# A change to a kernel

A Trainium2 kernel in raw Bass. Each change is traced through the code before it is run; then its result is given, and at the end why.

## The inputs

From the reference program:

~~~python
D_MODEL = 1024
BATCH = 1
SEQ = 512
DEPTH = 1
DEC_BATCH = 1
DEC_SEQ = 32
PAST_LEN = 512
CHUNK = 64
GDN_HEADS = 8
GDN_DK = 128
GDN_DV = 128
GDN_DIM = GDN_HEADS * GDN_DK
GDN_VDIM = GDN_HEADS * GDN_DV
QKV_DIM = 2 * GDN_DIM + GDN_VDIM
CONV_W = 4
LRU_WIDTH = D_MODEL
LRU_BLOCKS = 8
LRU_BW = LRU_WIDTH // LRU_BLOCKS
LRU_C = 8.0
V_END = QKV_DIM
Z_END = V_END + GDN_VDIM
B_END = Z_END + GDN_HEADS
A_END = B_END + GDN_HEADS
LX_END = A_END + LRU_WIDTH
IN_DIM = LX_END + LRU_WIDTH
MIX_DIM = GDN_VDIM + LRU_WIDTH
N_EXPERTS = 64
TOP_K = 8
N_GROUPS = 8
TOPK_GROUPS = 4
EXPERT_FF = 256
SHARED_FF = 256
ROUTED_SCALE = 2.5
MOE_BLOCK = 128
DN_ALPHA = (2.0 * DEPTH) ** 0.25
DN_BETA = (8.0 * DEPTH) ** -0.25
LN_EPS = 1e-5
RMS_EPS = 1e-6
kernel_name = 'hybrid_gdn_rglru_moe_stream_step'
~~~

The reference program's inputs, by name, type and shape:

~~~text
x_prompt: float32 [1, 512, 1024]
x_sample: float32 [1, 32, 1024]
state_gdn_conv: float32 [1, 1, 3, 3072]
state_gdn: float32 [1, 1, 8, 128, 128]
state_lru_conv: float32 [1, 1, 3, 1024]
state_lru: float32 [1, 1, 1024]
w_in: float32 [1, 1024, 6160]
gdn_conv_w: float32 [1, 4, 3072]
gdn_a_log: float32 [1, 8]
gdn_dt_bias: float32 [1, 8]
gdn_norm_w: float32 [1, 128]
lru_conv_w: float32 [1, 4, 1024]
lru_conv_b: float32 [1, 1024]
lru_wa: float32 [1, 8, 128, 128]
lru_ba: float32 [1, 1024]
lru_wx: float32 [1, 8, 128, 128]
lru_bx: float32 [1, 1024]
lru_lambda: float32 [1, 1024]
w_out: float32 [1, 2048, 1024]
ln1_g: float32 [1, 1024]
ln1_b: float32 [1, 1024]
router_w: float32 [1, 1024, 64]
router_bias: float32 [1, 64]
exp_w_gate: float32 [1, 64, 1024, 256]
exp_w_up: float32 [1, 64, 1024, 256]
exp_w_down: float32 [1, 64, 256, 1024]
sh_w_gate: float32 [1, 1024, 256]
sh_w_up: float32 [1, 1024, 256]
sh_w_down: float32 [1, 256, 1024]
ln2_g: float32 [1, 1024]
ln2_b: float32 [1, 1024]
~~~

## The kernel

This version passes the check below. Parts that the changes do not touch are left out, as marked.

~~~python
import functools
from contextlib import ExitStack
import numpy as np
import concourse.bass as bass
from concourse import mybir
F32 = mybir.dt.float32
BF16 = mybir.dt.bfloat16
I32 = mybir.dt.int32
U32 = mybir.dt.uint32
F32R = mybir.dt.float32r
ALU = mybir.AluOpType
ACT = mybir.ActivationFunctionType
AX = mybir.AxisListType
P = 128
D = 1024
SEQ = 512
DEC = 32
H = 8
DC = D // P
TILES = SEQ // P
# ... lines 21 to 27 left out
TW = S0 + DEC + 1
HALF = TW // 2
RW = TW + GAP
NE = 64
TOPK = 8
# ... lines 33 to 35 left out
FF = 256
FC = FF // P
# ... lines 38 to 42 left out
ALPHA = 2.0 ** 0.25
# ... lines 44 to 58 stand in the diff
                  ("dt", H), ("a_log", H), ("norm_w", 1), ("route_b", NE)):
    PARAMS[_name] = (_at, _n)
# ... lines 61 to 63 left out
    def __init__(self, engine, sem, base=0):
        self.engine, self.sem, self.n, self.base = engine, sem, 0, base
# ... lines 66 to 71 left out
    def link(self, instruction):
        self.done(instruction).wait()
class Views:
    def __init__(self, tile, table):
        self.tile, self.table = tile, table
    def __call__(self, name, *dims):
        at, n = self.table[name]
        view = self.tile[:, at:at + n]
        if dims:
            names = [f"d{i}" for i in range(len(dims))]
            view = view.rearrange(f"p ({' '.join(names)}) -> p {' '.join(names)}", **dict(zip(names, dims)))
        return view
# ... lines 84 to 97 left out
class Memory:
    def __init__(self, nc, ctx):
# ... lines 100 to 106 stand in the diff
        self.cleared = ctx.enter_context(nc.semaphore("table_cleared"))
        self.bank = [ctx.enter_context(nc.psum_tensor(f"bank{i}", [P, 512], F32)) for i in range(8)]
    def sbuf(self, ctx, name, words, dt=F32):
        return ctx.enter_context(self.nc.sbuf_tensor(name, [P, words], dt))
    def mixed_rows(self, ctx):
        self.zt = self.sbuf(ctx, "zt", DC * TW)
        self.lru = self.sbuf(ctx, "lru", DC * TW)
# ... lines 114 to 119 stand in the diff
        self.w_gu = [self.carve(self.wide, i * W_GU, W_GU) for i in range(RAW)]
        self.w_dn = [self.carve(tile, at, FC, D) for tile, at in
# ... lines 122 to 126 left out
    def carve(self, tile, at, *dims):
        n = int(np.prod(dims))
        view = tile[:, at:at + n]
        if len(dims) > 1:
            names = [f"d{i}" for i in range(len(dims))]
            view = view.rearrange(f"p ({' '.join(names)}) -> p {' '.join(names)}", **dict(zip(names, dims)))
        return view
def projection_stage(nc, mem, dram):
    with ExitStack() as ctx:
        def sem(name):
            return ctx.enter_context(nc.semaphore(name))
        C, PR = mem.consts, mem.params
        carve = mem.carve
        def take(name, *dims, dt=F32):
            return carve(mem.sbuf(ctx, name, int(np.prod(dims)), dt), 0, *dims)
# ... lines 142 to 150 left out
        zt = carve(mem.zt, 0, DC, TW)
        x_t, mult = zt, zt
        lru = carve(mem.lru, 0, DC, TW)
# ... lines 154 to 159 left out
        w_ba = carve(small, 0, DC, 2 * H)
# ... lines 161 to 177 left out
        s_g, s_gs, s_gread = sem("log_decay_ready"), sem("decay_summed"), sem("decay_exp_ready")
# ... lines 179 to 181 left out
        s_gelu = sem("lru_gates_ready")
# ... lines 183 to 188 stand in the diff
        block = ctx.enter_context(nc.Block())
        @block.sync
        def _(sp):
# ... lines 192 to 198 left out
            sp.dma_start(w_ba, dram["w_ba"]).then_inc(s_wba, 16)
            for half in range(2):
                ks = slice(4 * half, 4 * half + 4)
                sp.dma_start(x_t[:, ks, :], dram["x_t"][:, ks, :]).then_inc(s_x[half], 16)
# ... lines 203 to 208 stand in the diff
            sp.wait_ge(s_empty, 1)
            table = dram["slots"].rearrange("(c p e) w -> c p (e w)", p=P, e=NE)
            for chunk in range(TILES + 1):
                sp.dma_start(table[chunk], mem.ids[:, :]).then_inc(mem.cleared, 16)
# ... lines 213 to 216 left out
            sp.dma_start(dram["lru_last"], last_h).then_inc(s_out, 16)
# ... lines 218 to 223 stand in the diff
            pool.memset(empty[:, :, 2:4], 0.0).then_inc(s_empty, 1)
# ... lines 225 to 278 left out
                    nc.tensor.matmul(mem.bank[5][:, 0:n_d], C("tri"), g_.rearrange("p t h -> p (t h)"),
                                     start=True, stop=True)
                    nc.tensor.matmul(mem.bank[6][:, 0:n_d], C("ones"), g_.rearrange("p t h -> p (t h)"),
                                     start=True, stop=True).then_inc(s_gs, 1)
# ... lines 283 to 304 left out
            def gate(b):
                act.wait_ge(s_gate, b + 1)
                for m, out in enumerate((t_r, t_i)):
                    for half, part in enumerate(halves(out[:, b, :])):
                        last = nc.scalar.activation(part, mem.bank[4 + 2 * m + half][:, 0:HALF], ACT.Tanh,
                                                    bias=gate_half[:, m * DC + b:m * DC + b + 1], scale=0.5)
                last.then_inc(s_gateread, 1)
                act.wait_ge(s_gateread, b + 1)
                nc.scalar.activation(mult[:, b, :], t_r[:, b, :], ACT.Tanh, bias=c_neg[:, b:b + 1],
                                     scale=c_neg[:, b:b + 1])
                nc.scalar.activation(t_r[:, b, :], t_r[:, b, :], ACT.Exp, bias=c_lru[:, b:b + 1],
                                     scale=c_lru[:, b:b + 1]).then_inc(s_a, 1)
# ... lines 317 to 498 left out
def delta_rule_stage(nc, mem, dram, spent):
    with ExitStack() as ctx:
        def sem(name):
            return ctx.enter_context(nc.semaphore(name))
        C, PR = mem.consts, mem.params
        carve = mem.carve
        work = mem.sbuf(ctx, "delta_work", 22 * H * P)
        qkv = carve(mem.qkv, 0, NQ, TW)
        zt = carve(mem.zt, 0, DC, TW)
# ... lines 508 to 556 left out
        tiles = token_tiles()
# ... lines 558 to 565 left out
                    last = nc.tensor.matmul(mem.bank[6][0:w, j:j + 1], squares[:, j, 0:w], C("ones")[:, 0:1],
                                            start=True, stop=True)
                last.then_inc(s_ss, 1)
            def columns(t):
                _, at, w, _, _ = tiles[t]
                return [qkv[:, 8 * i:8 * i + 8, at:at + w] for i in range(3)]
# ... lines 572 to 584 left out
                    nc.tensor.matmul(in_bank(4 + g, w, w), C("ones")[0:w, 0:w], rg[0:w, hs, 0:w], start=True, stop=False)
# ... lines 586 to 611 left out
                            last = nc.tensor.transpose(out, left, C("ident")[0:w, 0:w])
# ... lines 613 to 625 left out
                            last = nc.tensor.transpose(out, left, C("ident")[0:w, 0:w])
# ... lines 627 to 786 left out
        def _(pool):
            pool.sem_clear(spent)
            def scale_masks(t, *of):
                _, _, w, levels, _ = tiles[t]
                pool.wait_ge(s_norm, t + 1)
                for level in of:
                    if level >= levels:
                        break
# ... lines 795 to 801 stand in the diff
# ... lines 802 to 810 left out
            def log_decays(t):
# ... lines 812 to 814 left out
                pool.tensor_tensor(rg[0:w, :, 0:w], C("tri")[0:w, 0:w].unsqueeze(1).to_broadcast([w, H, w]),
                                   g_[0:w, t, :].unsqueeze(2).to_broadcast([w, H, w]), ALU.mult).then_inc(s_rg, 1)
# ... lines 817 to 830 left out
        def _(dve):
# ... lines 832 to 935 left out
            def gate(t):
                _, at, w, _, _ = tiles[t]
                for g, hs in groups:
                    dve.wait_ge(s_ot, 2 * t + g + 1)
                    nc.vector.scalar_tensor_tensor(zt[:, hs, at:at + w], in_bank(6 + g, P, w), PR("norm_w"),
                                                   zt[:, hs, at:at + w], ALU.mult, ALU.mult).then_inc(s_otr, 1)
# ... lines 942 to 948 stand in the diff
# ... lines 949 to 975 left out
def load_expert(sp, mem, dram, b):
    i = b % RAW
    expert = dram["w_exp"][b]
    sp.dma_start(mem.w_gu[i], expert[:, 0:W_GU]).then_inc(mem.gu_loaded[i], 16)
    sp.dma_start(mem.w_dn[i], expert[:, W_GU:W_EXP].rearrange("p (c n) -> p c n", c=FC)).then_inc(mem.dn_loaded[i], 16)
# ... lines 981 to 984 left out
class Routing:
    def __init__(self, mem):
# ... lines 987 to 993 stand in the diff
        self.ids = mem.carve(mem.ids, 0, NE, 4)
        self.extra_expert, self.extra_chunk = (take(P).bitcast(I32) for _ in range(2))
        self.n_extra = take(2).bitcast(I32)
        self.count, self.n, self.upto, self.first, self.begun = (take(NE) for _ in range(5))
        self.over = take(NE, TILES)
        self.extra_col = take(2)
def layer_norm(nc, steps, x, stats, gain, bias):
    for i in range(2):
        last = nc.vector.bn_stats(stats[:, 6 * i:6 * i + 6], x[:, 512 * i:512 * i + 512])
    steps.link(last)
    steps.link(nc.vector.bn_aggr(stats[:, 12:14], stats[:, 0:12]))
    steps.done(nc.vector.scalar_tensor_tensor(x, x, stats[:, 12:13], gain, ALU.subtract, ALU.mult))
# ... lines 1006 to 1012 stand in the diff
            return ctx.enter_context(nc.semaphore(name))
        C, PR = mem.consts, mem.params
# ... lines 1015 to 1022 stand in the diff
            nonlocal at
            view = carve(work, at, *dims)
            at += int(np.prod(dims))
# ... lines 1026 to 1034 stand in the diff
        expert, weight, rank = take(TOPK), take(TOPK), take(TOPK)
        hot, hot_s = take(TOPK, NE), take(TOPK, NE)
# ... lines 1037 to 1040 left out
        before_b, ones_b = (ctx.enter_context(nc.sbuf_tensor(n, [P, P], BF16)) for n in ("before_bf16", "ones_bf16"))
# ... lines 1042 to 1051 stand in the diff
        s_extra, s_extra_row, s_v = sem("extra_blocks"), sem("extra_blocks_rows"), sem("mix_vector_steps")
# ... lines 1053 to 1214 stand in the diff
            nc.vector.tensor_copy(before_b[:, :], C("before"))
# ... lines 1216 to 1225 stand in the diff
                for n in range(NG):
# ... lines 1227 to 1249 left out
                nc.vector.tensor_copy(route.chosen[0:w, t, :], ma).then_inc(s_sel, 1)
# ... lines 1251 to 1253 left out
                steps.link(nc.vector.tensor_reduce(total[0:w, 0:1], weight[0:w], AX.X, ALU.add))
# ... lines 1255 to 1299 stand in the diff
                steps.link(nc.vector.tensor_tensor_scan(out=r.upto, data0=C("ones")[:, 0:NE], data1=r.n, initial=0.0,
                                                        op0=ALU.mult, op1=ALU.add))
                nc.vector.tensor_copy(r.n_extra[0:1, 0:1], r.upto[0:1, NE - 1:NE])
                steps.link(nc.vector.tensor_tensor(r.first, r.upto, r.n, ALU.subtract))
                steps.link(nc.vector.tensor_scalar(r.n, r.upto, C("row"), None, ALU.is_le))
                steps.link(nc.vector.tensor_reduce(r.extra_col[:, 0:1], r.n, AX.X, ALU.add))
                steps.link(nc.vector.tensor_scalar(r.extra_col[:, 0:1], r.extra_col[:, 0:1], NE - 1.0, None, ALU.min))
                steps.link(nc.vector.tensor_scalar(r.begun, r.first, C("row"), None, ALU.is_le))
                steps.link(nc.vector.tensor_tensor(r.begun, r.begun, r.first, ALU.mult))
                steps.link(nc.vector.tensor_reduce(r.extra_col[:, 1:2], r.begun, AX.X, ALU.max))
                steps.link(nc.vector.scalar_tensor_tensor(r.extra_col[:, 1:2], C("row"), 1.0, r.extra_col[:, 1:2],
                                                          ALU.add, ALU.subtract))
                nc.vector.tensor_scalar(r.extra_col[:, 1:2], r.extra_col[:, 1:2], float(TILES), None, ALU.min)\
# ... lines 1313 to 1341 stand in the diff
                                            in_=entry[0:w, t, j, :], in_offset=None, bounds_check=RANKS * NE - 1,
                                            oob_is_err=False).then_inc(s_listed, 16)
            pool.wait_ge(s_listed, 16 * TOPK * (TILES + 1))
            pool.dma_start(mem.ids[:, :], dram["slots"].rearrange("(c p e) w -> c p (e w)", p=P, e=NE)[0])\
# ... lines 1346 to 1352 stand in the diff
def expert_stage(nc, mem, dram, route):
    with ExitStack() as ctx:
        def sem(name):
            return ctx.enter_context(nc.semaphore(name))
        C = mem.consts
        carve = mem.carve
        def take(name, *dims, dt=F32):
            return carve(mem.sbuf(ctx, name, int(np.prod(dims)), dt), 0, *dims)
        w_gu, w_dn = mem.w_gu, mem.w_dn
# ... lines 1362 to 1366 left out
        act_g, hidden = (carve(mem.zt, D * ROWS + FF * i, FF) for i in range(2))
        hidden_t = carve(mem.zt, D * ROWS + 2 * FF, FC, P)
        y = [carve(mem.lru, D * i, D) for i in range(2)]
        x_t = carve(mem.lru, 2 * D, DC, P)
# ... lines 1371 to 1378 left out
        s_gu, s_g, s_hid, s_hdt, s_hdr = (sem("up_ready"), sem("gate_ready"), sem("hidden_ready"),
                                          sem("hidden_transposed"), sem("hidden_t_ready"))
# ... lines 1381 to 1469 left out
                        last = nc.tensor.transpose(mem.bank[h][:, P * k:P * k + P], rows[b % ROWS][:, at:at + P], C("ident"))
# ... lines 1471 to 1485 left out
            def transpose_hidden(b):
                pe.wait_ge(s_hid, b + 1)
                if b:
                    pe.wait_ge(s_hdr, b)
                for c in range(FC):
                    last = nc.tensor.transpose(mem.bank[6][:, P * c:P * c + P], hidden[:, P * c:P * c + P], C("ident"))
                last.then_inc(s_hdt, 1)
# ... lines 1493 to 1517 left out
                        last = nc.tensor.transpose(mem.bank[h][:, P * k:P * k + P], rows[0][:, at:at + P], C("ident"))
# ... lines 1519 to 1528 left out
                    last = nc.tensor.transpose(mem.bank[6][:, P * c:P * c + P], hidden[:, P * c:P * c + P], C("ident"))
# ... lines 1530 to 1649 left out
        def sem(name):
            return ctx.enter_context(nc.semaphore(name))
        def take(name, *dims):
            return mem.carve(mem.sbuf(ctx, name, int(np.prod(dims))), 0, *dims)
        C = mem.consts
# ... lines 1655 to 1658 left out
        stats = [take(f"stats{i}", 32) for i in range(2)]
        s_ln = sem("norm_loaded")
        s_acc = [sem("residual_loaded_0"), sem("residual_loaded_1")]
# ... lines 1662 to 1667 left out
        tiles = token_tiles()
# ... lines 1669 to 1703 left out
                        last = nc.tensor.matmul(mem.bank[2 * i + n][0:w, :], C("ident")[0:w, 0:w],
                                                got[i][0:w, j, 512 * n:512 * n + 512],
                                                start=(j == 0), stop=(j == BY_TENSOR - 1))
# ... lines 1707 to 1759 left out
def build(nc, dram):
    with ExitStack() as ctx:
        dram = dict(dram, h1=nc.dram_tensor("h1_rows", (T, D), F32, kind="Internal").ap(),
                    residual=nc.dram_tensor("residual_rows", (T, D), F32, kind="Internal").ap(),
                    slots=nc.dram_tensor("slot_table", (RANKS * NE, 4), U32, kind="Internal").ap(),
                    expert_rows=nc.dram_tensor("expert_rows", (T * TOPK, D), F32, kind="Internal").ap())
        mem = Memory(nc, ctx)
        route = Routing(mem)
        with ExitStack() as front:
# ... lines 1769 to 1774 left out
            mixing_stage(nc, mem, dram, route, spent)
# ... lines 1776 to 1785 stand in the diff
    put("before", p < q)
    put("ones", 1.0)
    put("masks", np.concatenate([((p >> l) % 2 == 1) & ((q >> l) == (p >> l) - 1) for l in range(LEVELS)], 1))
    put("future", np.where(q < p, -BIG, 0.0))
    put("experts", np.arange(NE)[None, :])
    t = np.arange(TILES + 1)[None, :]
    put("valid", (p + P * t) < T)
    put("row", p)
    put("ln_eps", LN_EPS)
    put("over", P * t)
    entries = np.zeros((P, TILES + 1, TOPK, 4))
    token = (p + P * t)[:, :, None]
# ... lines 1798 to 1804 stand in the diff
    x = {k: np.asarray(v) for k, v in inputs.items()}
# ... lines 1806 to 1809 left out
    both = np.concatenate([x["x_prompt"][0], x["x_sample"][0]])
    x_t = np.zeros((P, DC, TW), np.float32)
# ... lines 1812 to 1817 left out
    w_in = order.reshape(DC, P, NCH, P).transpose(2, 1, 0, 3)
    w_ba = w[:, z_end:lx].reshape(DC, P, 2 * H).transpose(1, 0, 2)
# ... lines 1820 to 1822 left out
    params = np.concatenate([
# ... lines 1824 to 1831 left out
    w_gu = np.stack([x["exp_w_gate"][0], x["exp_w_up"][0]], 2).reshape(NE, DC, P, 2 * FF).transpose(0, 2, 1, 3)
    w_dn = x["exp_w_down"][0].reshape(NE, FC, P, D).transpose(0, 2, 1, 3)
    w_exp = np.concatenate([w_gu.reshape(NE, P, -1), w_dn.reshape(NE, P, -1)], 2)
# ... lines 1835 to 1844 stand in the diff
    ins = {k: np.ascontiguousarray(v) for k, v in ins.items()}
# ... lines 1846 to 1849 left out
    dram = {}
    for name, a in ins.items():
        dram[name] = nc.dram_tensor(f"in_{name}", a.shape, mybir.dt.from_np(a.dtype), kind="ExternalInput").ap()
    for name, shape in outs.items():
        dram[name] = nc.dram_tensor(f"out_{name}", shape, F32, kind="ExternalOutput").ap()
    build(nc, dram)
    got = run_bass_kernel_spmd(nc, [{f"in_{k}": v for k, v in ins.items()}], core_ids=[0]).results[0]
    y, tails, states, last = (got[f"out_{n}"] for n in outs)
# ... lines 1858 to 1864 left out
~~~

## The check

Each version is built for the chip and then run in the instruction-level simulator with its race detector on. The run must end, and the outputs must be finite and agree with the reference within bounds. A version can fail by a data race, a semaphore race, a deadlock, NaN or inf, wrong values, a read of memory that it has not written, or a refusal by the build. The simulator fills memory that was never written with NaN and refuses most reads of bytes that still belong to an earlier tile.

## Change 1, to the kernel above

~~~diff
--- before.py
+++ after.py
@@ -44,15 +44,17 @@
 LN_EPS = 1e-5
 RMS_EPS = 1e-6
 BIG = 1e30
+ROUTING = 2 * P + 2 + 5 * NE + NE * TILES + 2
 LEVELS = 7
 CONSTS = {}
 _at = 0
-for _name, _n in (("ident", P), ("tri", P), ("before", P), ("ones", P), ("masks", LEVELS * P), ("future", P),
-                  ("experts", NE), ("valid", TILES + 1), ("row", 1), ("ln_eps", 1), ("over", TILES + 1),
+for _name, _n in (("ident", P), ("tri", P), ("before", P), ("ones", P), ("experts", NE), ("valid", TILES + 1), ("row", 1), ("ln_eps", 1), ("over", TILES + 1),
                   ("entries", (TILES + 1) * TOPK * 4)):
     CONSTS[_name] = (_at, _n)
     _at += _n
 N_CONSTS = _at
+DELTA_CONSTS = {"masks": (0, LEVELS * P), "future": (LEVELS * P, P)}
+N_DELTA_CONSTS = (LEVELS + 1) * P
 PARAMS = {}
 _at = 0
 for _name, _n in (("conv_w", 4 * 32), ("conv_b", 32), ("hist", 3 * 32), ("h0", DC), ("lam", DC), ("gate_b", 2 * DC),
@@ -100,7 +102,7 @@
         self.nc, self.ctx = nc, ctx
         self.consts = Views(self.sbuf(ctx, "consts", N_CONSTS), CONSTS)
         self.params = Views(self.sbuf(ctx, "params", N_PARAMS), PARAMS)
-        self.states = self.sbuf(ctx, "states", 2 * H * P)
+        self.routing = self.sbuf(ctx, "routing", ROUTING)
         self.chosen = self.sbuf(ctx, "chosen", (TILES + 1) * NE, BF16)
         self.passed = ctx.enter_context(nc.semaphore("waits_passed"))
         self.ids = self.sbuf(ctx, "slot_ids", NE * 4, U32)
@@ -114,6 +116,8 @@
     def delta_inputs(self, ctx):
         self.qkv = self.sbuf(ctx, "qkv", NQ * TW)
         self.decay = self.sbuf(ctx, "decay", 8 * (TILES + 1) * H)
+        self.states = self.sbuf(ctx, "states", 2 * H * P)
+        self.delta_consts = Views(self.sbuf(ctx, "delta_consts", N_DELTA_CONSTS), DELTA_CONSTS)
     def shared_weights(self, ctx):
         self.wide = self.sbuf(ctx, "wide", 2 * DC * D)
         self.last_down = self.sbuf(ctx, "last_down", FC * D)
@@ -183,6 +187,7 @@
         s_lru, s_lru_out, s_last = sem("channels_scanned"), sem("lru_outputs_ready"), sem("last_rows_ready")
         s_v = sem("vector_steps")
         s_out = sem("outputs_stored")
+        s_delta_consts = sem("delta_consts_loaded")
         s_empty = sem("empty_entries_ready")
         spent = range(s_const.num, s_empty.num + 1)
         empty = mem.ids[:, :].bitcast(F32).rearrange("p (e c) -> p e c", c=4)
@@ -203,6 +208,7 @@
             load(1, 1, True)
             sp.dma_start(mem.consts.tile[:, :], dram["consts"]).then_inc(s_const, 16)
             sp.dma_start(mem.params.tile[:, :], dram["params"]).then_inc(s_const, 16)
+            sp.dma_start(mem.delta_consts.tile[:, :], dram["delta_consts"]).then_inc(s_delta_consts, 16)
             load(2, 0)
             load(3, 1)
             sp.dma_start(gates, dram["gates"]).then_inc(s_gates, 16)
@@ -218,6 +224,7 @@
             sp.wait_ge(s_conv, 32)
             sp.dma_start(dram["tails"], tails[:, :, :]).then_inc(s_out, 16)
             sp.wait_ge(s_out, 32)
+            sp.wait_ge(s_delta_consts, 16)
         @block.gpsimd
         def _(pool):
             pool.memset(empty[:, :, 0:2], NO_ROW)
@@ -795,7 +802,7 @@
                     if mask_steps(t, level) > 2:
                         pool.wait_ge(s_p, inverse_steps(t, level - 2, 1) if level >= 2 else
                                      inverse_steps(t - 1, tiles[t - 1][3] - (2 - level), 1))
-                    mask = C("masks")[0:w, P * level:P * level + w]
+                    mask = mem.delta_consts("masks")[0:w, P * level:P * level + w]
                     pool.tensor_tensor(row_mask[mask_steps(t, level) % 2][0:w, :, 0:w], mask.unsqueeze(1).to_broadcast([w, H, w]),
                                        row_f[t % 2][0:w].unsqueeze(2).to_broadcast([w, H, w]), ALU.mult)\
                         .then_inc(s_mask, 1)
@@ -942,7 +949,7 @@
             nc.vector.memset(state[0], 0.0)
             nc.vector.tensor_copy(ident_b[:, :], C("ident"))
             nc.vector.tensor_copy(future_b[:, :].rearrange("p (h i) -> p h i", h=4),
-                                  C("future").unsqueeze(1).to_broadcast([P, 4, P]))
+                                  mem.delta_consts("future").unsqueeze(1).to_broadcast([P, 4, P]))
             nc.vector.tensor_tensor(egd, gtot, gsum, ALU.subtract).then_inc(s_setup, 1)
             dve.wait_ge(s_egd, 1)
             read_sums(0)
@@ -987,7 +994,7 @@
         at = 0
         def take(*dims):
             nonlocal at
-            view = mem.carve(mem.states, at, *dims)
+            view = mem.carve(mem.routing, at, *dims)
             at += int(np.prod(dims))
             return view
         self.chosen = mem.carve(mem.chosen, 0, TILES + 1, NE)
@@ -1006,7 +1013,9 @@
     steps.link(nc.vector.tensor_scalar(stats[:, 14:15], stats[:, 13:14], LN_EPS, None, ALU.add))
     rsqrt(nc, steps, stats[:, 15:16], stats[:, 14:15], (stats[:, 16:17], stats[:, 17:18]))
     return nc.vector.scalar_tensor_tensor(x, x, stats[:, 15:16], bias, ALU.mult, ALU.add)
-W_OUT_PARTS = (0, 1, 4, 9, 2 * DC)
+W_OUT_PARTS = (0, 1, 2, 4, DC)
+GROUPS = ((2, 3, 4), (0, 1))
+ORDER = (2, 3, 4, 0, 1)
 def mixing_stage(nc, mem, dram, route, spent):
     with ExitStack() as ctx:
         def sem(name):
@@ -1015,8 +1024,8 @@
         carve = mem.carve
         zt = carve(mem.zt, 0, DC, TW)
         lru = carve(mem.lru, 0, DC, TW)
-        w_out = carve(mem.wide, 0, 2 * DC, D)
-        n_work = 20352
+        w_out = carve(mem.wide, 0, DC, 2 * DC, P)
+        n_work = 22912
         work = mem.sbuf(ctx, "mixing_work", n_work)
         at = 0
         def take(*dims):
@@ -1026,9 +1035,11 @@
             return view
         w_gu, w_dn, w_router, ln = take(DC, 2 * FF), take(FC, D), take(DC, NE), take(2, D)
         h1 = [take(D) for _ in range(TILES + 1)]
-        h1_t = [take(DC, P) for _ in range(TILES)]
-        act_g, hidden, hidden_t = take(FF), take(FF), take(FC, P)
-        stats, scores, biased, masked = take(32), take(NE), take(NE), take(NE)
+        h1_t = take(DC, TW)
+        mixed = h1_t
+        act_g, hidden_t = [take(TW - 2 * P) for _ in range(2)], take(FC, TW)
+        stats, biased, masked = take(32), take(NE), take(NE)
+        scores = [take(NE) for _ in range(2)]
         best, group, group_best, group_f = take(NG, 8), take(NG), take(NG), take(NG)
         group_i, top_i = take(8).bitcast(U32), take(8).bitcast(U32)
         group_eq, group_on, penalty, top_v, total = take(NG, TOPG), take(NG), take(NG), take(8), take(2)
@@ -1042,10 +1053,11 @@
         s_w = [sem(f"w_out_loaded_{i}") for i in range(4)]
         s_sh, s_ln = sem("shared_loaded"), sem("norm_loaded")
         s_x = [sem(f"x_loaded_{t}") for t in range(TILES + 1)]
+        s_copied, s_turned = sem("mix_copied"), sem("mix_turned")
         s_mix, s_x1, s_h1, s_ht, s_htr = sem("mixed"), sem("mix_read"), sem("h1_ready"), sem("h1_transposed"), sem("h1_t_ready")
         s_scored, s_sc, s_gu, s_g, s_hid = (sem("scores_ready"), sem("scores_read"), sem("shared_up"),
                                             sem("shared_gate_ready"), sem("shared_hidden"))
-        s_hdt, s_hdr, s_dn, s_acc = sem("hidden_transposed"), sem("hidden_t_ready"), sem("shared_down"), sem("residual_ready")
+        s_dn, s_acc = sem("shared_down"), sem("residual_ready")
         s_h1out = [sem(f"h1_stored_{t}") for t in range(TILES + 1)]
         s_accout = sem("residual_stored")
         s_sel, s_rank, s_placed, s_count = sem("chosen_ready"), sem("ranks_ready"), sem("entries_placed"), sem("experts_counted")
@@ -1053,162 +1065,236 @@
         s_listed, s_ids = sem("entries_listed"), sem("slot_ids_loaded")
         block = ctx.enter_context(nc.Block())
         tiles = token_tiles()
-        def pair(t):
-            return (0, 6)[t % 2]
+        def columns(t):
+            return slice(tiles[t][1], tiles[t][1] + tiles[t][2])
+        def group_columns(g):
+            return slice(2 * P, TW - 1) if g == 0 else slice(0, 2 * P)
+        def down_pair(i):
+            return (4, 0, 4, 2, 0)[i]
         @block.sync
         def _(sp):
             def load_x(t):
                 w = tiles[t][2]
                 sp.dma_start(h1[t][0:w], dram["x_rows"][P * t:P * t + w, :]).then_inc(s_x[t], 16)
             for i, (a, b) in enumerate(zip(W_OUT_PARTS, W_OUT_PARTS[1:])):
-                sp.dma_start(w_out[:, a:b, :], dram["w_out"][:, a:b, :]).then_inc(s_w[i], 16)
-            load_x(0)
+                sp.dma_start(w_out[:, a:b], dram["w_out"][:, a:b]).then_inc(s_w[i], 16)
+            load_x(ORDER[0])
             sp.dma_start(ln, dram["norms"][:, 0:2, :]).then_inc(s_ln, 16)
             sp.dma_start(w_router, dram["w_router"]).then_inc(s_sh, 16)
-            load_x(1)
+            load_x(ORDER[1])
             n_gu = DC * 2 * FF
             sp.dma_start(w_gu, dram["w_sh"][:, 0:n_gu].rearrange("p (k n) -> p k n", k=DC)).then_inc(s_sh, 16)
             sp.dma_start(w_dn, dram["w_sh"][:, n_gu:].rearrange("p (k n) -> p k n", k=FC)).then_inc(s_sh, 16)
-            for t in range(2, TILES + 1):
+            for t in ORDER[2:]:
                 load_x(t)
-            for t, _, w, _, _ in tiles:
-                sp.wait_ge(s_h1, t + 1)
+            def store_h1(i):
+                t, w = ORDER[i], tiles[ORDER[i]][2]
+                sp.wait_ge(s_h1, i + 1)
                 sp.dma_start(dram["h1"][P * t:P * t + w, :], h1[t][0:w]).then_inc(s_h1out[t], 16)
-            sp.wait_ge(s_mix, TILES + 1)
+            for i in range(len(GROUPS[0])):
+                store_h1(i)
+            sp.wait_ge(s_mix, 2 * DC)
             for b in range(RAW):
                 load_expert(sp, mem, dram, b)
-            for t, _, w, _, _ in tiles:
-                sp.wait_ge(s_acc, t + 1)
+            for i in range(len(GROUPS[0]), TILES + 1):
+                store_h1(i)
+            for i, t in enumerate(ORDER):
+                w = tiles[t][2]
+                sp.wait_ge(s_acc, i + 1)
                 sp.dma_start(dram["residual"][P * t:P * t + w, :], h1[t][0:w]).then_inc(s_accout, 16)
             sp.wait_ge(s_accout, 16 * (TILES + 1))
         @block.tensor
         def _(pe):
-            def mix(t, chunks):
-                _, at, w, _, _ = tiles[t]
-                if t >= 2 and chunks[0] == 0:
-                    pe.wait_ge(s_x1, t - 1)
-                for f in chunks:
-                    if t == 0 and f in W_OUT_PARTS:
-                        pe.wait_ge(s_w[W_OUT_PARTS.index(f)], 16)
-                    half = (zt if f < DC else lru)[:, f % DC, at:at + w]
-                    for n in range(2):
-                        last = nc.tensor.matmul(mem.bank[pair(t) + n][0:w, :], half, w_out[:, f, 512 * n:512 * n + 512],
-                                                start=(f == 0), stop=(f == 2 * DC - 1))
-                if chunks[-1] == 2 * DC - 1:
+            def mix(g, d, fs):
+                n, cols = DC * g + d, group_columns(g)
+                if fs[0] == 0:
+                    if n >= 2:
+                        pe.wait_ge(s_copied, n - 1)
+                    if g == 0 and d in W_OUT_PARTS:
+                        pe.wait_ge(s_w[W_OUT_PARTS.index(d)], 16)
+                for f in fs:
+                    last = nc.tensor.matmul(mem.bank[d % 2][:, 0:cols.stop - cols.start], w_out[:, d, f, :],
+                                            (zt if f < DC else lru)[:, f % DC, cols],
+                                            start=(f == 0), stop=(f == 2 * DC - 1))
+                if fs[-1] == 2 * DC - 1:
                     last.then_inc(s_mix, 1)
-            def score(t):
-                w = tiles[t][2]
-                pe.wait_ge(s_h1, t + 1)
-                if t:
-                    pe.wait_ge(s_htr, t)
+            def turn_mixed(i):
+                t, w = ORDER[i], tiles[ORDER[i]][2]
+                pe.wait_ge(s_copied, DC if t in GROUPS[0] else 2 * DC)
+                if i:
+                    pe.wait_ge(s_x1, i)
+                for d in range(DC):
+                    last = nc.tensor.transpose(mem.bank[2 + d // 4][0:w, P * (d % 4):P * (d % 4) + P],
+                                               mixed[:, d, columns(t)], C("ident"))
+                last.then_inc(s_turned, 1)
+            def turn_h1(i):
+                t, w = ORDER[i], tiles[ORDER[i]][2]
+                pe.wait_ge(s_h1, i + 1)
+                if i:
+                    pe.wait_ge(s_htr, i)
                 for k in range(DC):
-                    last = nc.tensor.transpose(mem.bank[2 + k // 4][:, P * (k % 4):P * (k % 4) + w],
+                    last = nc.tensor.transpose(mem.bank[4 + k // 4][:, P * (k % 4):P * (k % 4) + w],
                                                h1[t][0:w, P * k:P * k + P], C("ident")[0:w, 0:w])
                 last.then_inc(s_ht, 1)
-                if t == 0:
+            def score(i):
+                t, w = ORDER[i], tiles[ORDER[i]][2]
+                if i == 0:
                     pe.wait_ge(s_sh, 48)
-                pe.wait_ge(s_htr, t + 1)
-                if t:
-                    pe.wait_ge(s_placed, t)
+                else:
+                    pe.wait_ge(s_sc, i)
+                pe.wait_ge(s_htr, i + 1)
                 for k in range(DC):
-                    last = nc.tensor.matmul(mem.bank[4][0:w, 0:NE], h1_t[t % TILES][:, k, 0:w], w_router[:, k, :],
+                    last = nc.tensor.matmul(mem.bank[6][0:w, 0:NE], h1_t[:, k, columns(t)], w_router[:, k, :],
                                             start=(k == 0), stop=(k == DC - 1))
                 last.then_inc(s_scored, 1)
-            def ranks(t):
-                pe.wait_ge(s_sel, t + 1)
-                for other in range(t + 1):
-                    last = nc.tensor.matmul(mem.bank[4][:, NE:2 * NE], before_b[:, :] if other == t else ones_b[:, :],
-                                            route.chosen[:, other, :], start=(other == 0), stop=(other == t))
+            def ranks(i):
+                pe.wait_ge(s_sel, i + 1)
+                if i:
+                    pe.wait_ge(s_placed, i)
+                for other in range(i + 1):
+                    last = nc.tensor.matmul(mem.bank[7][:, 0:NE], before_b[:, :] if other == i else ones_b[:, :],
+                                            route.chosen[:, ORDER[other], :], start=(other == 0), stop=(other == i))
                 last.then_inc(s_rank, 1)
-            def shared_up(t):
-                w = tiles[t][2]
-                if t:
-                    pe.wait_ge(s_hid, t)
+            def shared_up(u, part):
+                g, c = u // FC, u % FC
+                cols = group_columns(g)
+                if part == 0:
+                    if u == 0:
+                        pe.wait_ge(s_copied, 2 * DC)
+                    elif u == 1:
+                        pe.wait_ge(s_x1, TILES + 1)
+                    else:
+                        pe.wait_ge(s_hid, u - 1)
+                    pe.wait_ge(s_htr, len(GROUPS[0]) if g == 0 else TILES + 1)
                 for k in range(DC):
-                    last = nc.tensor.matmul(mem.bank[5][0:w, :], h1_t[t % TILES][:, k, 0:w], w_gu[:, k, :],
+                    last = nc.tensor.matmul(mem.bank[2 * (u % 2) + part][:, 0:cols.stop - cols.start],
+                                            w_gu[:, k, FF * part + P * c:FF * part + P * c + P], h1_t[:, k, cols],
                                             start=(k == 0), stop=(k == DC - 1))
                 last.then_inc(s_gu, 1)
-            def transpose_hidden(t):
-                w = tiles[t][2]
-                pe.wait_ge(s_hid, t + 1)
-                if t:
-                    pe.wait_ge(s_hdr, t)
-                for c in range(FC):
-                    last = nc.tensor.transpose(mem.bank[2][:, P * c:P * c + w], hidden[0:w, P * c:P * c + P],
-                                               C("ident")[0:w, 0:w])
-                last.then_inc(s_hdt, 1)
-            def shared_down(t):
-                w = tiles[t][2]
-                pe.wait_ge(s_hdr, t + 1)
-                if t < 2:
-                    pe.wait_ge(s_x1, TILES + t)
-                else:
-                    pe.wait_ge(s_acc, t - 1)
+            def shared_down(i):
+                t, w = ORDER[i], tiles[ORDER[i]][2]
+                pe.wait_ge(s_hid, (FC, 2 * FC - 1, FC, 2 * FC, 2 * FC)[i])
+                if i == 0:
+                    pe.wait_ge(s_htr, TILES + 1)
+                elif i in (2, 4):
+                    pe.wait_ge(s_acc, i - 1 if i == 2 else 2)
                 for n in range(2):
                     for c in range(FC):
-                        last = nc.tensor.matmul(mem.bank[pair(t + 1) + n][0:w, :], hidden_t[:, c, 0:w],
+                        last = nc.tensor.matmul(mem.bank[down_pair(i) + n][0:w, :], hidden_t[:, c, columns(t)],
                                                 w_dn[:, c, 512 * n:512 * n + 512], start=(c == 0), stop=(c == FC - 1))
                 last.then_inc(s_dn, 1)
-            mix(0, range(2 * DC))
-            for t in range(TILES):
-                mix(t + 1, range(0, 6))
-                score(t)
-                mix(t + 1, range(6, 14))
-                ranks(t)
-                mix(t + 1, range(14, 2 * DC))
-            shared_up(0)
-            score(TILES)
-            for t in range(TILES + 1):
-                transpose_hidden(t)
-                if t == 1:
-                    ranks(TILES)
-                    for t2 in range(TILES + 1):
-                        last = nc.tensor.matmul(mem.bank[3][:, 0:NE], ones_b[:, :], route.chosen[:, t2, :],
-                                                start=(t2 == 0), stop=(t2 == TILES))
-                    last.then_inc(s_count, 1)
-                if t < TILES:
-                    shared_up(t + 1)
-                if t == TILES - 1:
-                    pe.wait_ge(s_extra, 1)
-                    for i in range(2):
-                        last = nc.tensor.matmul(mem.bank[3][0:1, P * i:P * i + P], route.extra_col[:, i:i + 1],
-                                                C("ident"), start=True, stop=True)
-                    last.then_inc(s_extra_row, 1)
-                shared_down(t)
+            def count():
+                pe.wait_ge(s_sc, TILES + 1)
+                for t in range(TILES + 1):
+                    last = nc.tensor.matmul(mem.bank[6][:, NE:2 * NE], ones_b[:, :], route.chosen[:, t, :],
+                                            start=(t == 0), stop=(t == TILES))
+                last.then_inc(s_count, 1)
+            def extra_rows():
+                pe.wait_ge(s_extra, 1)
+                for i in range(2):
+                    last = nc.tensor.matmul(mem.bank[7][0:1, 2 * P + P * i:3 * P + P * i], route.extra_col[:, i:i + 1],
+                                            C("ident"), start=True, stop=True)
+                last.then_inc(s_extra_row, 1)
+            halves = (range(0, DC), range(DC, 2 * DC))
+            for d in range(DC):
+                mix(0, d, range(2 * DC))
+            mix(1, 0, halves[0])
+            turn_mixed(0)
+            mix(1, 0, halves[1])
+            turn_mixed(1)
+            mix(1, 1, range(2 * DC))
+            turn_h1(0)
+            mix(1, 2, halves[0])
+            score(0)
+            mix(1, 2, halves[1])
+            turn_mixed(2)
+            turn_h1(1)
+            mix(1, 3, halves[0])
+            score(1)
+            mix(1, 3, halves[1])
+            ranks(0)
+            mix(1, 4, range(2 * DC))
+            mix(1, 5, halves[0])
+            turn_h1(2)
+            mix(1, 5, halves[1])
+            score(2)
+            mix(1, 6, range(2 * DC))
+            ranks(1)
+            mix(1, 7, range(2 * DC))
+            turn_mixed(3)
+            shared_up(0, 0)
+            ranks(2)
+            shared_up(0, 1)
+            turn_mixed(4)
+            turn_h1(3)
+            shared_up(1, 0)
+            score(3)
+            shared_up(1, 1)
+            turn_h1(4)
+            shared_down(0)
+            score(4)
+            ranks(3)
+            shared_up(2, 0)
+            shared_up(2, 1)
+            shared_up(3, 0)
+            ranks(4)
+            count()
+            shared_up(3, 1)
+            for i in range(1, TILES + 1):
+                shared_down(i)
+                if i == 3:
+                    extra_rows()
         @block.scalar
         def _(act):
-            def scored(t):
-                w = tiles[t][2]
-                act.wait_ge(s_ht, t + 1)
-                if t == TILES:
-                    act.wait_ge(s_gu, 1)
-                for i in range(2):
-                    last = nc.scalar.activation(h1_t[t % TILES][:, 4 * i:4 * i + 4, 0:w],
-                                                mem.bank[2 + i][:, :].rearrange("p (k i) -> p k i", k=4)[:, :, 0:w],
+            def copy_mixed(n):
+                g, d = n // DC, n % DC
+                cols = group_columns(g)
+                act.wait_ge(s_mix, n + 1)
+                nc.scalar.activation(mixed[:, d, cols], mem.bank[d % 2][:, 0:cols.stop - cols.start], ACT.Copy)\
+                    .then_inc(s_copied, 1)
+            def copy_h1(i):
+                t, w = ORDER[i], tiles[ORDER[i]][2]
+                act.wait_ge(s_ht, i + 1)
+                for h in range(2):
+                    last = nc.scalar.activation(h1_t[:, 4 * h:4 * h + 4, columns(t)],
+                                                mem.bank[4 + h][:, :].rearrange("p (k i) -> p k i", k=4)[:, :, 0:w],
                                                 ACT.Copy)
                 last.then_inc(s_htr, 1)
-                act.wait_ge(s_scored, t + 1)
-                if t:
-                    act.wait_ge(s_sel, t)
-                nc.scalar.activation(scores[0:w], mem.bank[4][0:w, 0:NE], ACT.Tanh, scale=0.5).then_inc(s_sc, 1)
-            def gate(t):
-                w = tiles[t][2]
-                act.wait_ge(s_gu, t + 1)
-                if t:
-                    act.wait_ge(s_hid, t)
-                nc.scalar.activation(act_g[0:w], mem.bank[5][0:w, 0:FF], ACT.Silu).then_inc(s_g, 1)
-            for t in range(TILES):
-                scored(t)
+            def scored(i):
+                w = tiles[ORDER[i]][2]
+                act.wait_ge(s_scored, i + 1)
+                if i >= 2:
+                    act.wait_ge(s_placed, i - 1)
+                nc.scalar.activation(scores[i % 2][0:w], mem.bank[6][0:w, 0:NE], ACT.Tanh, scale=0.5).then_inc(s_sc, 1)
+            def gate(u):
+                cols = group_columns(u // FC)
+                act.wait_ge(s_gu, 2 * u + 1)
+                if u >= 2:
+                    act.wait_ge(s_hid, u - 1)
+                nc.scalar.activation(act_g[u % 2][:, 0:cols.stop - cols.start],
+                                     mem.bank[2 * (u % 2)][:, 0:cols.stop - cols.start], ACT.Silu).then_inc(s_g, 1)
+            for n in range(DC + 2):
+                copy_mixed(n)
+            copy_h1(0)
+            scored(0)
+            copy_mixed(DC + 2)
+            copy_h1(1)
+            scored(1)
+            for n in range(DC + 3, DC + 5):
+                copy_mixed(n)
+            copy_h1(2)
+            copy_mixed(DC + 5)
+            scored(2)
+            for n in range(DC + 6, 2 * DC):
+                copy_mixed(n)
             gate(0)
-            scored(TILES)
-            for t, _, w, _, _ in tiles:
-                act.wait_ge(s_hdt, t + 1)
-                if t:
-                    act.wait_ge(s_dn, t)
-                nc.scalar.activation(hidden_t[:, :, 0:w], mem.bank[2][:, 0:FC * P]
-                                     .rearrange("p (c i) -> p c i", c=FC)[:, :, 0:w], ACT.Copy).then_inc(s_hdr, 1)
-                if t < TILES:
-                    gate(t + 1)
+            copy_h1(3)
+            gate(1)
+            scored(3)
+            copy_h1(4)
+            scored(4)
+            gate(2)
+            gate(3)
         @block.vector
         def _(dve):
             steps = Steps(dve, s_v)
@@ -1216,10 +1302,10 @@
             nc.vector.tensor_copy(ones_b[:, :], C("ones"))
             steps.link(nc.vector.memset(route.chosen, 0.0))
             steps.link(nc.vector.tensor_copy(entry.rearrange("p t j c -> p (t j c)"), C("entries")))
-            def choose(t):
-                w = tiles[t][2]
-                dve.wait_ge(s_sc, t + 1)
-                sc, bi, ma = scores[0:w], biased[0:w], masked[0:w]
+            def choose(i):
+                t, w = ORDER[i], tiles[ORDER[i]][2]
+                dve.wait_ge(s_sc, i + 1)
+                sc, bi, ma = scores[i % 2][0:w], biased[0:w], masked[0:w]
                 experts = C("experts")[0:w]
                 steps.link(nc.vector.tensor_scalar(sc, sc, 0.5, 0.5, ALU.mult, ALU.add))
                 steps.link(nc.vector.tensor_tensor(bi, sc, PR("route_b")[0:w], ALU.add))
@@ -1255,45 +1341,45 @@
                 steps.link(nc.vector.reciprocal(total[0:w, 1:2], total[0:w, 0:1]))
                 steps.link(nc.vector.tensor_scalar(entry_f[0:w, t, :, 2], weight[0:w], total[0:w, 1:2],
                                                    SCALE, ALU.mult, ALU.mult))
-            def place(t):
-                w = tiles[t][2]
-                dve.wait_ge(s_rank, t + 1)
+            def place(i):
+                t, w = ORDER[i], tiles[ORDER[i]][2]
+                dve.wait_ge(s_rank, i + 1)
                 steps.link(nc.vector.tensor_tensor(
-                    hot_s[0:w], hot[0:w], mem.bank[4][0:w, NE:2 * NE].unsqueeze(1).to_broadcast([w, TOPK, NE]), ALU.mult))
+                    hot_s[0:w], hot[0:w], mem.bank[7][0:w, 0:NE].unsqueeze(1).to_broadcast([w, TOPK, NE]), ALU.mult))
                 steps.link(nc.vector.tensor_reduce(rank[0:w], hot_s[0:w], AX.X, ALU.add))
                 nc.vector.scalar_tensor_tensor(dest[0:w, t, :], rank[0:w], float(NE), expert[0:w], ALU.mult, ALU.add)\
                     .then_inc(s_placed, 1)
-                dve.wait_ge(s_placed, t + 1)
-            def normalise(t):
-                w = tiles[t][2]
+                dve.wait_ge(s_placed, i + 1)
+            def normalise(i):
+                t, w = ORDER[i], tiles[ORDER[i]][2]
                 dve.wait_ge(s_x[t], 16)
-                dve.wait_ge(s_mix, t + 1)
+                dve.wait_ge(s_turned, i + 1)
                 for n in range(2):
                     half = h1[t][0:w, 512 * n:512 * n + 512]
-                    last = nc.vector.scalar_tensor_tensor(half, half, ALPHA, mem.bank[pair(t) + n][0:w, :],
-                                                          ALU.mult, ALU.add)
+                    last = nc.vector.scalar_tensor_tensor(half, half, ALPHA, mem.bank[2 + n][0:w, :], ALU.mult, ALU.add)
                 last.then_inc(s_x1, 1)
-                dve.wait_ge(s_x1, t + 1)
+                dve.wait_ge(s_x1, i + 1)
                 layer_norm(nc, steps, h1[t][0:w], stats[0:w], ln[0:w, 0, :], ln[0:w, 1, :]).then_inc(s_h1, 1)
-            def shared_hidden(t):
-                w = tiles[t][2]
-                dve.wait_ge(s_g, t + 1)
-                if t:
-                    dve.wait_ge(s_hdt, t)
-                nc.vector.tensor_tensor(hidden[0:w], act_g[0:w], mem.bank[5][0:w, FF:2 * FF], ALU.mult).then_inc(s_hid, 1)
-            def add_shared(t):
-                w = tiles[t][2]
-                dve.wait_ge(s_dn, t + 1)
+            def shared_hidden(u):
+                cols = group_columns(u // FC)
+                dve.wait_ge(s_g, u + 1)
+                dve.wait_ge(s_gu, 2 * u + 2)
+                nc.vector.tensor_tensor(hidden_t[:, u % FC, cols], act_g[u % 2][:, 0:cols.stop - cols.start],
+                                        mem.bank[2 * (u % 2) + 1][:, 0:cols.stop - cols.start], ALU.mult)\
+                    .then_inc(s_hid, 1)
+            def add_shared(i):
+                t, w = ORDER[i], tiles[ORDER[i]][2]
+                dve.wait_ge(s_dn, i + 1)
                 dve.wait_ge(s_h1out[t], 16)
                 for n in range(2):
                     half = h1[t][0:w, 512 * n:512 * n + 512]
-                    last = nc.vector.scalar_tensor_tensor(half, half, ALPHA, mem.bank[pair(t + 1) + n][0:w, :],
+                    last = nc.vector.scalar_tensor_tensor(half, half, ALPHA, mem.bank[down_pair(i) + n][0:w, :],
                                                           ALU.mult, ALU.add)
                 last.then_inc(s_acc, 1)
             def list_extra():
                 r = route
                 dve.wait_ge(s_count, 1)
-                steps.link(nc.vector.tensor_copy(r.count, mem.bank[3][:, 0:NE]))
+                steps.link(nc.vector.tensor_copy(r.count, mem.bank[6][:, NE:2 * NE]))
                 steps.link(nc.vector.tensor_tensor(r.over, r.count.unsqueeze(2).to_broadcast([P, NE, TILES]),
                                                    C("over")[:, 1:].unsqueeze(1).to_broadcast([P, NE, TILES]), ALU.is_gt))
                 steps.link(nc.vector.tensor_reduce(r.n, r.over, AX.X, ALU.add))
@@ -1313,29 +1399,38 @@
                     .then_inc(s_extra, 1)
             dve.wait_ge(s_ln, 16)
             normalise(0)
-            for t in range(TILES):
-                choose(t)
-                place(t)
-                normalise(t + 1)
+            normalise(1)
+            choose(0)
+            normalise(2)
+            place(0)
+            choose(1)
+            place(1)
+            choose(2)
+            normalise(3)
+            place(2)
+            normalise(4)
             shared_hidden(0)
-            choose(TILES)
+            choose(3)
             shared_hidden(1)
-            place(TILES)
-            for t in range(TILES + 1):
-                add_shared(t)
-                if t + 2 <= TILES:
-                    shared_hidden(t + 2)
-                if t == 0:
-                    list_extra()
+            place(3)
+            choose(4)
+            shared_hidden(2)
+            place(4)
+            add_shared(0)
+            list_extra()
+            shared_hidden(3)
+            for i in range(1, TILES + 1):
+                add_shared(i)
             dve.wait_ge(s_extra_row, 1)
-            nc.vector.tensor_copy(route.extra_expert[0:1, :], mem.bank[3][0:1, 0:P])
-            nc.vector.tensor_copy(route.extra_chunk[0:1, :], mem.bank[3][0:1, P:2 * P])
+            nc.vector.tensor_copy(route.extra_expert[0:1, :], mem.bank[7][0:1, 2 * P:3 * P])
+            nc.vector.tensor_copy(route.extra_chunk[0:1, :], mem.bank[7][0:1, 3 * P:4 * P])
         @block.gpsimd
         def _(pool):
             pool.sem_clear(spent)
             pool.wait_ge(mem.cleared, 16 * (TILES + 1))
-            for t, _, w, _, _ in tiles:
-                pool.wait_ge(s_placed, t + 1)
+            for i, t in enumerate(ORDER):
+                w = tiles[t][2]
+                pool.wait_ge(s_placed, i + 1)
                 for j in range(TOPK):
                     pool.indirect_dma_start(out=dram["slots"],
                                             out_offset=bass.IndirectOffsetOnAxis(ap=dest[0:w, t, j:j + 1], axis=0),
@@ -1346,7 +1441,7 @@
                 .then_inc(s_ids, 16)
             for t in range(TILES + 1):
                 pool.wait_ge(s_h1out[t], 16)
-            pool.wait_ge(s_mix, TILES + 1)
+            pool.wait_ge(s_mix, 2 * DC)
             pool.wait_ge(s_ids, 16)
             for b in range(ROWS):
                 read_tokens(pool, dram, mem.rows[b], route.ids[:, b, 0:1]).then_inc(mem.rows_gathered[b], 16)
@@ -1776,10 +1871,11 @@
             expert_stage(nc, mem, dram, route)
         combine_stage(nc, mem, dram, route)
 def constant_tables():
-    c = np.zeros((P, N_CONSTS), np.float32)
+    c, d = np.zeros((P, N_CONSTS), np.float32), np.zeros((P, N_DELTA_CONSTS), np.float32)
     def put(name, value):
-        at, n = CONSTS[name]
-        c[:, at:at + n] = value
+        table, out = (CONSTS, c) if name in CONSTS else (DELTA_CONSTS, d)
+        at, n = table[name]
+        out[:, at:at + n] = value
     p, q = np.arange(P)[:, None], np.arange(P)[None, :]
     put("ident", p == q)
     put("tri", p <= q)
@@ -1798,7 +1894,7 @@
     entries[..., 0] = token
     entries[..., 1] = token * TOPK + np.arange(TOPK)
     put("entries", entries.reshape(P, -1))
-    return c
+    return c, d
 def kernel(**inputs):
     from concourse import bacc
     from concourse.bass_utils import run_bass_kernel_spmd
@@ -1835,10 +1931,11 @@
     s_gu = np.stack([x["sh_w_gate"][0], x["sh_w_up"][0]], 1).reshape(DC, P, 2 * FF).transpose(1, 0, 2)
     s_dn = x["sh_w_down"][0].reshape(FC, P, D).transpose(1, 0, 2)
     w_sh = np.concatenate([s_gu.reshape(P, -1), s_dn.reshape(P, -1)], 1)
+    consts, delta_consts = constant_tables()
     ins = {
-        "consts": constant_tables(), "params": params, "x_t": x_t, "x_rows": both, "w_in": w_in, "w_ba": w_ba,
+        "consts": consts, "delta_consts": delta_consts, "params": params, "x_t": x_t, "x_rows": both, "w_in": w_in, "w_ba": w_ba,
         "gates": gates, "state": x["state_gdn"][0, 0].transpose(1, 0, 2),
-        "w_out": x["w_out"][0].reshape(2 * DC, P, D).transpose(1, 0, 2),
+        "w_out": x["w_out"][0].reshape(2 * DC, P, DC, P).transpose(1, 2, 0, 3),
         "norms": np.stack([rows(x[n][0]) for n in ("ln1_g", "ln1_b", "ln2_g", "ln2_b")], 1),
         "w_router": x["router_w"][0].reshape(DC, P, NE).transpose(1, 0, 2), "w_sh": w_sh, "w_exp": w_exp,
     }
~~~

### Trace

1. The hunks in order.
- Constants: "masks" and "future" leave `CONSTS` for `DELTA_CONSTS`; `ROUTING` is new.
- `Memory`: `routing` replaces the persistent `states`; `states` and `delta_consts` are allocated in `delta_inputs`.
- Projection: `s_delta_consts`, one DMA, one closing wait on SP.
- Delta stage: two readers renamed.
- `Routing`: carved from `mem.routing`.
- Mixing: `w_out` becomes [P,8,16,128]; the product is computed transposed into `mixed` (= `h1_t`) by column groups, transposed back, then normalised. Tiles run in `ORDER` 2,3,4,0,1. Banks: mix 0/1, `turn_mixed` 2/3, `turn_h1` 4/5, scores 6, ranks 7, `shared_up` 0-3, `shared_down` 4/5, 0/1, 2/3. `s_copied` and `s_turned` are added; `s_hdt` and `s_hdr` go.
- Host: `constant_tables` returns two arrays; `w_out` is relaid.

2. Delta constants: who writes them? `sp.dma_start(mem.delta_consts.tile[:, :], dram["delta_consts"])` increments `s_delta_consts` by 16, and SP ends with `wait_ge(s_delta_consts, 16)` inside the projection block. The renamed readers come in the next stage. The semaphore is created before `s_empty`, so it falls within `spent`, and its DMA is finished before the clear.

3. `ROUTING` = 256+2+320+256+2 = 836. The takes are 2·128, 2, 5·64, 64·4 and 2, also 836.

4. Space in mixing, from the printed allocations, assuming S0 near 515 (TW 548; its definition is not printed). Words: consts 748, params 369, routing 836, chosen 160, ids 256, zt and lru 8768, wide 16384, last_down 2048, work 22912, two bf16 squares 128. The sum is 52609 words, 210436 bytes, against about 212992 usable by the Trainium skill's SBUF page. It fits by about 2.5 KB; an unseen allocation could narrow that. Within `work`, the visible large takes are 8704 + 5120 + 8·548 + 2·292 + 2·548 + 288 = 20176. The old takes left at most 1440 words for the rest, giving at most 21616 of 22912.

5. Mix arithmetic. Host `reshape(16,P,8,P).transpose(1,2,0,3)` gives [p,d,f,n]. `w_out[:, d, f, :]` as stationary operand and `zt/lru[:, f, cols]` as moving operand give features d by tokens. Group 0 is columns 256 to TW-1, about 291 wide, under 512. Weight waits fall at d = 0,1,2,4, matching `W_OUT_PARTS`. Group 0 now also reads the gap columns between 512 and S0. Are they written? `x_t` fills all of zt and `mult[:, b, :]` writes whole rows; for lru the writing lines are left out, so this remains a small risk. Gap results never enter a tile's `columns(t)`.

6. Banks 0/1: mix n waits `s_copied` >= n-1, meaning copy n-2, the last user of that bank. n=2 waits 1, n=10 waits 9, n=15 waits 14. Closed.

7. Banks 2/3: `turn_mixed(i)` waits `s_x1` >= i, after `normalise(i-1)` has read. It waits `s_copied` 8 for tiles 2,3,4 and 16 for 0,1. `shared_up(1,0)` waits `s_x1` 5. `shared_up(3,0)` waits `s_hid` 2, which follows `gate(1)` through `s_g` 2.

8. Does `copy_h1` overwrite `mixed` too early? It waits `s_ht` i+1, raised by `turn_h1(i)`, which follows `turn_mixed(i)` on PE; matmuls complete in program order. It writes only tile t's columns. Copies 8 to 15 write group 1, while the `h1_t` written by then is in group 0. Disjoint.

9. Deadlock, first half. PE: turn_mixed(0), turn_mixed(1), mix 9, turn_h1(0), mix 10a (needs copy 8), score(0). ACT: copies 0 to 9, copy_h1(0), scored(0), copy 10. Copy 10 needs mix 10b, which follows score(0), which needs only `s_htr` 1. turn_mixed(2) needs `s_x1` 2, and turn_h1(1) needs `s_h1` 2; DVE runs normalise(0) and normalise(1) before choose(0). score(1) needs copy_h1(1), after copy 10: available. mix 12 needs copy 10, and mix 13 needs copy 11, which follows scored(1). turn_h1(2) needs `s_h1` 3 from normalise(2), ahead of place(0). ACT's copy 13 needs mix 13b, ahead of score(2). `scored(2)` needs `s_placed` 1; ranks(0) is already issued. mix 15 needs copy 13, placed before scored(2). No cycle.

10. Deadlock, second half. ranks(2) needs choose(2), which precedes normalise(3). turn_mixed(4) needs `s_x1` 4, from normalise(3), ahead of place(2). shared_up(1,0) needs normalise(4), which follows place(2), fed by the earlier ranks(2). score(3) needs copy_h1(3), after gate(0) (`s_gu` 1). gate(1) needs `s_gu` 3, already issued. shared_down(0) needs `s_hid` 2: choose(3) between needs scored(3), itself fed by score(3). ranks(3) needs `s_placed` 3, from place(2). shared_up(2,0) needs `s_hid` 1. ranks(4) needs `s_sel` 5 and `s_placed` 4; shared_hidden(2), standing before place(4), needs `s_gu` 6, issued before ranks(4). shared_hidden(3) needs `s_gu` 8, and DVE's preceding list_extra needs only count. extra_rows waits `s_extra`, set by then. Everything advances.

11. Down banks. i=0 uses 4/5 after `s_htr` 5. i=1 uses 0/1 after `s_hid` 3, so gate(2) and shared_hidden(2) are done. i=2 uses 4/5 after `s_acc` 1. i=3 uses 2/3 after `s_hid` 4. i=4 uses 0/1 after `s_acc` 2. Each is released.

12. Banks 6 and 7. `score(i)` waits `s_sc` i; count waits `s_sc` 5. `ranks(i)` waits `s_placed` i; extra_rows follows list_extra, after place(4). Thus a new start flag clears bits only of finished groups.

13. Buffers. `scores[i % 2]` is rewritten after `s_placed` i-1, covering choose(i-2). `hot` and `expert` are single, yet choose and place alternate strictly. `act_g[u % 2]` is rewritten after `s_hid` u-1. `hidden_t` covers each group per chunk; tile 4 needs `s_hid` 2, tiles 0 and 1 need 4. shared_hidden has one PSUM input, legal on VectorE.

14. Ranks by `ORDER`: before plus all ones over earlier processed tiles remains a unique numbering, so slots differ only in order. `chosen` is zeroed first, including tile 4's unused rows. Could a left-out line in choose still wait `s_sel` with t+1? Unseen; not assumed.

15. DMA. SP stores 0 to 2, waits `s_mix` 16 and then overwrites `wide`; Pool waits the same count before gathering into `mem.rows`. Mix matmuls are the last readers. add_shared waits `s_h1out[t]` before rewriting h1.

16. No fault was found. The riskiest new access is `h1_t` sharing bytes with `mixed`, closed by `act.wait_ge(s_ht, i + 1)` behind PE's earlier `turn_mixed(i)`. Remaining doubt lies in SBUF space, lru gap columns and unseen lines of choose. The forecast is a pass.

Verdict before the run: it passes the check (chance of passing: 82 in 100).

### Result

The version passed the check. It also gave the right result on a Trainium2 chip.

## Why change 1 passed

A near version failed with a data race:

~~~text
PsumBankConflict: PSUM bank conflict (core 0): DVE READ(bank7) and the earlier PE WRITE(bank7) both use PSUM bank 7, partitions 0-31, and nothing orders them: the earlier instruction is PE instruction #4027 and engine DVE is only synchronized with PE instructions through #4022.
Prior Instruction I-5960 :  PE Matmult out=[dt.float32@bank7_set+128:[[512, 128], [1, 64]]] in=[dt.bfloat16@chosen_set+256:[[320, 128], [1, 64]], dt.bfloat16@ones_bf16_set:[[128, 128], [1, 128]]] start_tensor_calc=False stop_tensor_calc=True tile_size=(128, 128) tile_position=(0, 0)  update:S[experts_counted]++1
[cut]
~~~

From that version to this one:

~~~diff
--- before.py
+++ after.py
@@ -1185,6 +1185,7 @@
                 last.then_inc(s_dn, 1)
             def count():
+                pe.wait_ge(s_sc, TILES + 1)
                 for t in range(TILES + 1):
-                    last = nc.tensor.matmul(mem.bank[7][:, 2 * NE:3 * NE], ones_b[:, :], route.chosen[:, t, :],
+                    last = nc.tensor.matmul(mem.bank[6][:, NE:2 * NE], ones_b[:, :], route.chosen[:, t, :],
                                             start=(t == 0), stop=(t == TILES))
                 last.then_inc(s_count, 1)
@@ -1379,5 +1380,5 @@
                 r = route
                 dve.wait_ge(s_count, 1)
-                steps.link(nc.vector.tensor_copy(r.count, mem.bank[7][:, 2 * NE:3 * NE]))
+                steps.link(nc.vector.tensor_copy(r.count, mem.bank[6][:, NE:2 * NE]))
                 steps.link(nc.vector.tensor_tensor(r.over, r.count.unsqueeze(2).to_broadcast([P, NE, TILES]),
                                                    C("over")[:, 1:].unsqueeze(1).to_broadcast([P, NE, TILES]), ALU.is_gt))
~~~

The place that could most easily break is `count()`, issued on PE right after `ranks(4)` and just before `shared_up(3, 1)`. DVE's `place(4)` waits only for `s_rank` 5 and then reads `mem.bank[7][0:w, 0:NE]`, so the next PE matmuls can run beside that read.

In the near version `count()` wrote `mem.bank[7][:, 2 * NE:3 * NE]` with no wait. The message names PE writing `bank7_set+128`, with `experts_counted` as its update, against a DVE read of bank 7. DVE was synchronized with PE only through #4022, and the write is #4027. The gap of five equals `count()`'s five matmuls, so #4022 fits the last matmul of `ranks(4)`. The message does not print the reader, but only `place(4)` is left: `list_extra` waits for `s_count`, the closing copies wait for `s_extra_row`, and the earlier `place` calls end before `ranks(4)` through `s_placed`. The columns are disjoint, but the Trainium skill's PSUM page says two engines collide by bank and 32-partition quadrant, whatever the columns.

Here `count()` writes `mem.bank[6][:, NE:2 * NE]`. The last reader of bank 6 before it is ACT in `scored(4)`, and `pe.wait_ge(s_sc, TILES + 1)` orders the write behind that read. DVE reads bank 6 only in `list_extra`, after `dve.wait_ge(s_count, 1)`. On bank 7, `extra_rows()` follows `place(4)` through `s_extra`.

The trace in hindsight. One clause is false: step 9 says that `score(0)` needs only `s_htr` 1, but it also waits for `s_sh` 48, three loads that SP issues without waiting, so the step's conclusion stands. Step 12 decided the place that matters: "count waits s_sc 5" and "extra_rows follows list_extra, after place(4)" are the right orderings. Its conclusion speaks only of start flags and written bits, though; it does not state the hazard the near version met, two engines in one bank at once, nor set `count()` beside `place(4)`. Step 16 named the `h1_t` and `mixed` overlap as riskiest instead.

Step 4's sum recounts to 52609 words, 210436 bytes, under its assumed TW of 548. Steps 4, 5 and 14 left doubts about unprinted lines: SBUF space, lru gap columns, waits inside `choose`. The pass settles all three for this version under the check; the right result on the chip is reported as well.

To carry over. When new matmuls go into a spare column range of a PSUM bank, find every other engine's last access to that whole bank and quadrant, and the wait on PE that orders the write after it. Disjoint columns do not separate two engines.
